# A change to a kernel

A Trainium2 kernel in raw Bass. Each change is traced through the code before it is run; then its result is given, and at the end why.

## The inputs

From the reference program:

~~~python
D_MODEL = 1024
BATCH = 1
SEQ = 256
DEPTH = 2
HEAD_DIM = 64
ROT_DIM = HEAD_DIM // 4
ROPE_THETA = 500000.0
NORM_EPS = 1e-6
NEG_INF = -1e30
MOBA_HEADS = 8
MOBA_BLOCK = 256
MOBA_TOPK = 3
MOBA_Q_CHUNK = 32
NSA_HEADS = 8
NSA_KV_HEADS = 2
NSA_GROUP = NSA_HEADS // NSA_KV_HEADS
NSA_CMP_LEN = 32
NSA_CMP_STRIDE = 16
NSA_CMP_HIDDEN = 256
NSA_SEL_BLOCK = 64
NSA_SEL_TOPK = 16
NSA_WINDOW = 512
NSA_Q_CHUNK = 32
NSA_FORCE = 1e4
DIFF_HEADS = 8
DIFF_QK_DIM = HEAD_DIM
DIFF_V_DIM = 2 * HEAD_DIM
DIFF_Q_CHUNK = 128
FFN_HIDDEN = -(-8 * D_MODEL // (3 * 256)) * 256
MOBA_W = MOBA_HEADS * HEAD_DIM
NSA_Q_W = NSA_HEADS * HEAD_DIM
NSA_KV_W = 3 * 2 * NSA_KV_HEADS * HEAD_DIM
NSA_GATE_W = 3 * NSA_HEADS
SPARSE_IN = 3 * MOBA_W + NSA_Q_W + NSA_KV_W + NSA_GATE_W
SPARSE_SPLITS = [MOBA_W, 2 * MOBA_W, 3 * MOBA_W, 3 * MOBA_W + NSA_Q_W, 3 * MOBA_W + NSA_Q_W + NSA_KV_W]
SPARSE_OUT = MOBA_W + NSA_Q_W
DIFF_OUT = DIFF_HEADS * DIFF_V_DIM
GRID_W = 64
CTX_LEN = 256
def setup_inputs(seed=0):
    out = dict(first_inputs(seed))
    for name, value in second_inputs(seed + 1).items():
        if name != "x":
            out[name + "_2"] = value
    return out
def setup_inputs(seed=0):
    import zlib
    import numpy as np
    out = dict(_drawn_inputs(seed))
    spreads = {}
    factors = {'attn_norm': 4.057,
     'moba_q_norm': 8.0,
     'moba_k_norm': 8.0,
     'nsa_q_norm': 8.0,
     'nsa_k_norm': 8.0,
     'nsa_cmp_pos': 7.296,
     'diff_q_norm': 8.0,
     'diff_k_norm': 8.0,
     'diff_out_norm': 5.885,
     'ctx_2': 4.216,
     'norm_g_2': 4.592,
     'pool_scale_2': 8.0,
     'attn_q_g_2': 28.529,
     'attn_k_g_2': 27.093,
     'final_g_2': 8.243}
    for name, (base, spread) in spreads.items():
        noise = np.random.default_rng([zlib.crc32(name.encode()), seed]).standard_normal(out[name].shape)
        drawn = base * np.exp(spread * noise) if base else spread * noise
        out[name] = __import__('jax').numpy.asarray(drawn.astype(out[name].dtype))
    for name, factor in factors.items():
        out[name] = (out[name] * factor).astype(out[name].dtype)
    return out
~~~

## The kernel

This version passes the check below. Parts that the changes do not touch are left out, as marked.

~~~python
from contextlib import ExitStack
import numpy as np
import concourse.bass as bass
from concourse import mybir
F32 = mybir.dt.float32
F32R = mybir.dt.float32r
BF16 = mybir.dt.bfloat16
I32 = mybir.dt.int32
ALU = mybir.AluOpType
ACT = mybir.ActivationFunctionType
AX = mybir.AxisListType.X
P = 128
D = 1024
S = 256
TT = S // P
# ... lines 16 to 18 left out
HD = 64
# ... lines 20 to 22 left out
EPS = 1e-6
# ... lines 24 to 30 left out
CONST_COLS = {}
# ... lines 32 to 34 left out
    CONST_COLS[_name] = (_at, _at + _n)
    _at += _n
NCONST = _at
# ... lines 38 to 81 left out
def build(nc, x, c, positions, ada_w, ada_b, attn_norm, ffn_norm, ffn_w_gate, ffn_w_up, ffn_w_down,
# ... lines 83 to 88 left out
    with stack:
        def sb(name, shape, dt=F32):
            return stack.enter_context(nc.sbuf_tensor(name, shape, dt))
        sems = {}
        def sem(name):
            if name not in sems:
                sems[name] = stack.enter_context(nc.semaphore(name))
            return sems[name]
# ... lines 97 to 101 left out
        work = sb("work", [P, 16384])
# ... lines 103 to 107 left out
        cst = sb("cst", [P, NCONST])
# ... lines 109 to 115 left out
        gains = sb("gains", [P, 8, HD])
        gains2 = sb("gains2", [P, 2, HD2])
# ... lines 118 to 122 left out
        lam_p = sb("lam_p", [P, 4, HD])
        lam_s = sb("lam_s", [P, 8])
        mark = sb("mark", [P, 4])
        stat = sb("stat", [P, 64])
        rstat = sb("rstat", [P, 64])
# ... lines 128 to 132 left out
        hbuf = sb("hbuf", [P, 2, 512])
        rowsum = sb("rowsum", [P, 48])
        rowmax = sb("rowmax", [P, 2, 4])
# ... lines 136 to 143 left out
        def const(name):
            a, b = CONST_COLS[name]
            return cst[:, a:b]
        def wk(a, n):
            return work[:, a:a + n]
# ... lines 149 to 164 left out
        KC, KS, KW, VC, MV, VS, VW, NG = 1536, 1664, 1792, 1920, 2048, 2560, 2688, 2816
# ... lines 166 to 168 left out
        kvl = wk(2048, 2048).rearrange("p (t n) -> p t n", t=TT)
        q3 = wk(4096, 2048).rearrange("p (t n) -> p t n", t=TT)
# ... lines 171 to 175 left out
        def seg(name, kind, srcs, count, width=1024):
# ... lines 177 to 181 left out
        for n, parts in enumerate(SP_PARTS):
# ... lines 183 to 206 left out
        def unit_parts(s_, i, dst):
# ... lines 208 to 211 left out
            if kind in ("row", "down"):
                parts, col = [], 0
# ... lines 214 to 232 left out
        tile0_done, quarter_done = sem("tile0_done"), sem("quarter_done")
# ... lines 234 to 240 left out
        def end_of(name):
            return by_name[name]["base"] + by_name[name]["count"] - 1
# ... lines 243 to 273 left out
        for _ in range(8):
# ... lines 275 to 284 left out
        for _ in range(4):
# ... lines 286 to 294 left out
        for _ in range(12):
# ... lines 296 to 326 left out
        act_emptied, dve_emptied = sem("act_emptied"), sem("dve_emptied")
        act_count, dve_count = [0], [0]
# ... lines 329 to 363 left out
        SPARSE_TURNS = [(0, 0, "act"), (2, 1, "dve"), (4, 3, "act"), (6, 0, "dve"),
                        (14, 4, "blocks"), (16, 5, "blocks"), (12, 3, "act"), (8, 6, "dve"), (10, 2, "act")]
        TURNED_BY = {e: [g for g, s_ in enumerate(SPARSE_TURNS) if s_[2] == e] for e in ("act", "dve")}
# ... lines 367 to 374 left out
        def att(stage):
            a = Att()
            a.n = stage
            a.scores, a.negmax, a.exps = sem(f"a{stage}_scores"), sem(f"a{stage}_negmax"), sem(f"a{stage}_exps")
# ... lines 379 to 381 left out
            a.width = 512 if stage == 3 else 384
            a.maps = 1 if stage == 1 else 2
            a.lag = 1 if stage == 3 else 2
            a.scaled = sem(f"a{stage}_scaled")
            base = {0: 12288, 1: 10240, 3: 10240}[stage]
            a.depth = 3 if stage == 0 else 2
            a.p = wk(base, 2 * a.depth * a.width).rearrange("p (b m n) -> p b m n", b=a.depth, m=2)
            base += 2 * a.depth * a.width
            if stage == 1:
                a.mix = wk(base, 2 * a.width).rearrange("p (b m n) -> p b m n", b=2, m=1)
                base += 2 * a.width
            a.pt = wk(base, 2 * a.maps * a.width).rearrange("p (b m n) -> p b m n", b=2, m=a.maps)
            a.scale = float(HD2 if stage == 3 else HD) ** -0.5
# ... lines 395 to 400 stand in the diff
            if layer == 0:
                if n == 0:
                    views = [r0[:, t, 0:1024].rearrange("p (a b d) -> p a b d", a=2, b=8) for t in range(TT)]
                else:
                    views = [r0[:, t, 1024:VC].rearrange("p (a b d) -> p a b d", a=1, b=14) for t in range(TT)]
                return views, HD, [wk(7728 + 1024 * t, 1024) for t in range(TT)], gains[:, 0:2, :] if n == 0 else None, n
            if layer == 1:
                views = [r1[:, t, 1024 * n:1024 * n + 1024].rearrange("p (a b d) -> p a b d", a=1, b=16) for t in range(TT)]
                return views, HD, [wk(6144 + 2048 * t, 1024) for t in range(TT)], gains[:, 6 + n:7 + n, :], 5 + n
            rows, gn, nh = ((kvc, 1, 4), (q3, 0, 8), (kvl, 1, 4))[n]
            views = [rows[:, t, 0:nh * P].rearrange("p (a b d) -> p a b d", a=1, b=nh) for t in range(TT)]
            return views, HD2, [wk(6144 + 1024 * t, 1024) for t in range(TT)], gains2[:, gn:gn + 1, :], 14 + n
        def squares_of(views, sq):
            a, b, d = views[0].shape[1:4]
            return [q[:, 0:a * b * d].rearrange("p (a b d) -> p a b d", a=a, b=b) for q in sq]
        block = stack.enter_context(nc.Block())
        @block.sync
        def _(sp):
            ld = sem("small_params")
            sp.dma_start(cst[:, :], consts).then_inc(ld, 16)
# ... lines 421 to 450 left out
            def small_loads():
                g = sem("gains_landed")
                rows = [moba_q_norm[0:1], moba_k_norm[0:1], nsa_q_norm[0:1], nsa_k_norm[0, 0:1], nsa_k_norm[0, 1:2],
                        nsa_k_norm[0, 2:3], diff_q_norm[0:1], diff_k_norm[0:1]]
                for n, row in enumerate(rows):
                    sp.dma_start(gains[:, n, :], row.to_broadcast([P, HD])).then_inc(g, 16)
                sp.dma_start(gains2[:, 0, :], attn_q_g_2[0:1].to_broadcast([P, HD2])).then_inc(g, 16)
                sp.dma_start(gains2[:, 1, :], attn_k_g_2[0:1].to_broadcast([P, HD2])).then_inc(g, 16)
                sp.dma_start(gain_o[:, :], diff_out_norm[0:1].to_broadcast([P, HD2])).then_inc(g, 16)
                for n in range(4):
                    sp.dma_start(lam_p[:, n, :], diff_lambda[0, n:n + 1].to_broadcast([P, HD])).then_inc(g, 16)
# ... lines 462 to 475 left out
            sp.dma_start(final_g, final_g_2.rearrange("(a n) -> a n", a=1).to_broadcast([P, D])).then_inc(sem("final_landed"), 16)
# ... lines 477 to 483 left out
        def _(act):
# ... lines 485 to 490 left out
            def link(ins):
                chained[0] += 1
                ins.then_inc(chain, 1)
                act.wait_ge(chain, chained[0])
            def split_half(u, h):
                s_ = seg_of(u)
                w = unit_width(s_)
                part = slice(h * w // 2, (h + 1) * w // 2)
                nc.scalar.activation(whi[:, u % SPLIT_SLOTS, part], raw_view("w", u)[:, part], ACT.Copy).then_inc(hi_ready, 1)
            def split_to(last):
                while split_next[0] <= min(last, UNITS - 1):
                    u = split_next[0]
                    split_next[0] += 1
                    raw_wait(act, "w", u)
                    if u >= SPLIT_SLOTS:
                        act.wait_ge(unit_done, u - SPLIT_SLOTS + 1)
                    for h in range(2):
                        split_half(u, h)
# ... lines 509 to 515 left out
            def hidden_out(s_, i):
                u = s_["base"] + i
                tag = s_["name"][2:]
                if s_["kind"] == "pair":
# ... lines 520 to 524 left out
                    nc.scalar.activation(hbuf[:, n % 2, :], ps[:, H_BANKS[i % 4], :], ACT.Silu).then_inc(hact_done, 1)
                else:
# ... lines 527 to 529 left out
                    nc.scalar.activation(hbuf[:, b, :], ps[:, H_BANKS[i % 4], :], ACT.Relu).then_inc(hact_done, 1)
                    act.wait_ge(hact_done, hid_base[tag] + i + 1)
                    at = 512 * i
                    nc.scalar.activation(hid[:, at:at + 512], hbuf[:, b, :], ACT.Square).then_inc(hid_done, 1)
# ... lines 534 to 551 left out
            def square_heads(layer, n):
                views, _, sq, _, panel = heads_of(layer, n)
                act.wait_ge(act_emptied, act_count[panel + 1])
                act.wait_ge(dve_emptied, dve_count[panel + 1])
                for v, q in zip(views, squares_of(views, sq)):
                    nc.scalar.activation(q, v, ACT.Square).then_inc(head_squares, 1)
            def row_segment(name, hold=2, heads=None, hooks=None):
                s_ = by_name[name]
                last = end_of(name)
                split_to(s_["base"] + 2)
                for i in range(s_["count"] - 1):
                    split_to(min(s_["base"] + i + 3, last + hold))
                    if i == 0 and heads is not None:
                        square_heads(*heads)
                    if hooks is not None and i in hooks:
                        hooks[i]()
            def sparse_turn(g):
                r, bank, _ = SPARSE_TURNS[g]
                act.wait_ge(sem("turned0"), g + 1)
                nc.scalar.activation(qt0[:, r:r + 2, :].rearrange("p a b -> p (a b)"), ps[:, bank, :], ACT.Copy).then_inc(sem("turn_act0"), 1)
            def panel_rows(rows, col, width):
                act.wait_ge(tile0_done, ROW_PANELS.index(panel_no[0]) + 1)
                for h in range(2):
                    w = min(512, width - 512 * h)
                    nc.scalar.activation(rows[:, 0, col + 512 * h:col + 512 * h + w], ps[:, D_BANKS[h], 0:w], ACT.Copy).then_inc(act_emptied, 1)
            def next_panel():
                panel_no[0] += 1
            def norm_rows():
# ... lines 580 to 588 left out
                def square(t, h):
                    if n > 0:
                        act.wait_ge(sem("res_ready"), 4 * RESIDUALS_BEFORE[n] - 3 + 2 * t + h)
                    nc.scalar.activation(junk[:, 2 * t + h, :], res[:, strm, t, 512 * h:512 * h + 512], ACT.Square, scale=1.0 / 32.0,
                                         accum_out=sums[:, n % 2, t, h:h + 1]).then_inc(sem("squares"), 1)
# ... lines 594 to 603 left out
                if n < len(NORMS):
                    act.wait_ge(sem("rstd0"), n + 1)
                    for h in range(2):
                        cols = slice(512 * h, 512 * h + 512)
                        nc.scalar.activation(xn[:, 0, cols], res[:, strm, 0, cols], ACT.Identity, bias=0.0, scale=rstat[:, 0:1]).then_inc(sem("xn_ready0"), 1)
# ... lines 609 to 625 left out
            def gate():
                e = gate_no[0]
                gate_no[0] += 1
                if e > 0:
                    act.wait_ge(dve_emptied, dve_count[res_panels[e - 1] + 1])
# ... lines 631 to 639 left out
            def sparse_attention():
                a = ATT[0]
                def exps(i):
                    act.wait_ge(a.negmax, i + 1)
                    if i >= a.depth:
                        act.wait_ge(a.turned, i - a.depth + 1)
                    for m in range(2):
                        for lo, hi, r in ((0, 128, 0), (128, 384, 1)):
                            ins = nc.scalar.activation(a.p[:, i % a.depth, m, lo:hi], ps[:, 2 * (i % 2) + m, lo:hi], ACT.Exp, scale=a.scale,
                                                       bias=rowmax[:, i % 2, 2 * m + r:2 * m + r + 1],
                                                       accum_out=rowsum[:, 4 * i + 2 * m + r:4 * i + 2 * m + r + 1])
                    ins.then_inc(a.exps, 1)
                def copy_pt(i):
# ... lines 653 to 655 left out
                    nc.scalar.activation(a.pt[:, i % 2, :, :], ps[:, 4:6, 0:a.width], ACT.Copy).then_inc(a.pT, 1)
# ... lines 657 to 659 left out
                for i in range(a.steps + a.lag + 1):
                    if i < a.steps:
                        exps(i)
                    if i == 2:
                        act.wait_ge(extra_used, 4 * CMP_AFTER + 4)
                        nc.scalar.activation(hide, ps[0:64, 6, 256:512], ACT.Exp, scale=-1.0).then_inc(sem("cmp_exp1"), 1)
                    if i == 6:
                        act.wait_ge(sem("cmp_shift"), 1)
                        nc.scalar.activation(cmp_s, cmp_s, ACT.Exp, scale=float(HD) ** -0.5).then_inc(sem("cmp_exp"), 1)
# ... lines 669 to 672 left out
                    if i in (8, 9):
                        split_to(end_of("in0_2") + i - 7)
            def attention(stage):
                a = ATT[stage]
                def exps(i):
                    act.wait_ge(a.negmax, i + 1)
                    if i >= 2:
                        if stage == 1:
                            act.wait_ge(a.mixed, i - 1)
                        else:
                            act.wait_ge(a.turned, i - 1)
                    for m in range(2):
                        bank = 2 * (i % 2) + m
                        if stage == 3:
                            spans = ((0, 512, 0),)
                        else:
                            spans = ((0, 128, 0), (128, 384, 1))
# ... lines 690 to 697 stand in the diff
                    if i >= 2:
                        act.wait_ge(a.pv, i - 1)
                    if stage == 1:
                        src = ps[:, 4 + i % 2, 0:a.width]
                        dst = a.pt[:, i % 2, 0, :]
                    else:
                        src = ps[:, 4:6, 0:a.width]
                        dst = a.pt[:, i % 2, :, :]
                    nc.scalar.activation(dst, src, ACT.Copy).then_inc(a.pT, 1)
                for i in range(a.steps + a.lag + 1):
                    if i < a.steps:
# ... lines 709 to 716 left out
            for n, (blk, col) in enumerate(((0, 96), (1, 104), (1, 112))):
                ins = nc.scalar.activation(cpad[:, blk, :, n // 2:n // 2 + 1], paramT[:, col:col + 8].rearrange("p (k a) -> p k a", a=1), ACT.Silu)
# ... lines 719 to 724 left out
            split_to(0)
# ... lines 726 to 729 left out
            for n, w in enumerate((1024, 1024, 792)):
                row_segment(f"in0_{n}", hold=0 if n == 2 else 2, heads=(0, n - 1) if n else None,
                            hooks={1: gate, 2: early_turns} if n == 2 else None)
                panel_rows(r0, 1024 * n, w)
                next_panel()
                if n < 2:
                    split_to(end_of(f"in0_{n}") + 3)
            for g in TURNED_BY["act"][2:]:
                sparse_turn(g)
            act.wait_ge(dve_emptied, 6)
            act.wait_ge(act_emptied, 6)
            nc.scalar.activation(gsig[:, :, :], r0[:, :, NG:SP_IN], ACT.Exp, scale=-1.0).then_inc(sem("gsig_exp"), 1)
            sparse_attention()
            row_segment("out0", hold=1)
            next_panel()
            norm(end_of("out0") + 3)
            stream("up0")
            stream("down0", hold_last=True)
            next_panel()
            norm(end_of("down0") + 3)
            for n in range(3):
                row_segment(f"in1_{n}", heads=(1, n - 1) if n else None)
                panel_rows(r1, 1024 * n, 1024)
# ... lines 753 to 760 stand in the diff
            out_turn(1)
            row_segment("out1", hold=1)
            next_panel()
            norm(end_of("out1") + 3)
            stream("up1")
            stream("down1", hold_last=True)
            next_panel()
            for s_ in range(2):
                norm(end_of("down1" if s_ == 0 else "down20") + 3)
                gate_no[0] += 1
                next_panel()
                norm(end_of(f"pool{s_}") + 3)
# ... lines 773 to 775 left out
            norm(end_of("down21") + 3)
            row_segment("kvc")
            panel_rows(kvc, 0, 1024)
            next_panel()
            norm(end_of("kvc") + 3)
            for n, (name, rows) in enumerate((("q3", q3), ("kvl", kvl))):
                row_segment(name, heads=(3, n))
                panel_rows(rows, 0, 1024)
                next_panel()
                if name == "kvl":
                    square_heads(3, 2)
                if name == "q3":
                    split_to(end_of(name) + 3)
# ... lines 789 to 800 left out
        def _(pool):
# ... lines 802 to 813 left out
            def pool_loads(name):
                lo_wait(pool, by_name[name]["base"] + by_name[name]["count"] - 1, 1)
                pool.dma_start(wk(0, 2048), pool_mats).then_inc(sem("pool_landed"), 16)
                pool.dma_start(wk(2048, D), pool_scale_2[0:1].to_broadcast([P, D])).then_inc(sem("pool_landed"), 16)
# ... lines 818 to 826 left out
        def _(dve):
# ... lines 828 to 841 left out
            def link(ins):
                need(put(ins))
            def vector_out(n=1):
                for _ in range(n):
                    g = vector_no[0]
                    vector_no[0] += 1
                    dve.wait_ge(extra_used, EXTRA.index(("ada", g, 3)) + 1)
                    dve.wait_ge(bias_landed[g % MOD_SLOTS], bias_count(g))
                    m = modrow[:, g % MOD_SLOTS, :]
                    nc.vector.tensor_tensor(m, ps[:, ADA_BANK, 0:256], m, ALU.add).then_inc(mod_rows, 1)
# ... lines 852 to 865 left out
            def split_to(last):
                while split_next[0] <= min(last, UNITS - 1):
                    u = split_next[0]
                    split_next[0] += 1
                    w = unit_width(seg_of(u))
                    for h in range(2):
                        part = slice(h * w // 2, (h + 1) * w // 2)
                        dve.wait_ge(hi_ready, 2 * u + h + 1)
                        nc.vector.tensor_tensor(wlo[:, u % SPLIT_SLOTS, part], raw_view("w", u)[:, part], whi[:, u % SPLIT_SLOTS, part].bitcast(F32),
                                                ALU.subtract).then_inc(lo_ready, 1)
            def split_hidden(s_, i):
                d = down_index(s_["base"] + i)
                dve.wait_ge(act_hi_ready, d + 1)
                nc.vector.tensor_tensor(act_lo[:, d % 2, :], hid[:, 512 * i:512 * i + 512], act_hi[:, d % 2, :].bitcast(F32), ALU.subtract).then_inc(act_lo_ready, 1)
            def hidden_out(s_, i):
# ... lines 881 to 888 left out
                nc.vector.tensor_tensor(hid[:, at:at + 512], ps[:, H_BANKS[i % 4], :], hbuf[:, n % 2, :], ALU.mult).then_inc(hid_done, 1)
# ... lines 890 to 907 left out
            def row_segment(name, hold=2, heads=None):
                s_ = by_name[name]
                last = end_of(name)
                split_to(s_["base"] + 2)
                for i in range(s_["count"]):
                    if i < s_["count"] - 1:
                        split_to(min(s_["base"] + i + 3, last + hold))
                    if heads is not None:
                        heads(i)
            def panel_rows(rows, col, width):
                dve.wait_ge(unit_done, panel_end[panel_no[0]])
                panel_no[0] += 1
                for h in range(2):
                    w = min(512, width - 512 * h)
                    nc.vector.tensor_copy(rows[:, 1, col + 512 * h:col + 512 * h + w], ps[:, D_BANKS[2 + h], 0:w]).then_inc(dve_emptied, 1)
            def half_sum(t):
# ... lines 924 to 926 left out
                nc.vector.tensor_scalar(root[:, 2 + t:3 + t], sums[:, n % 2, t, 0:1], EPS, None, ALU.add).then_inc(sem("half_sum"), 1)
            def residual(strm, follow=True):
# ... lines 929 to 941 left out
                for t in range(TT):
                    for h in range(2):
# ... lines 944 to 950 left out
                        nc.vector.tensor_tensor(tmp[:, t, cols], ps[:, D_BANKS[q], :], gate_b[:, cols], ALU.mult).then_inc(dve_emptied, 1)
                        dve.wait_ge(dve_emptied, dve_count[n] + q + 1)
                        nc.vector.tensor_tensor(res[:, strm, t, cols], res[:, strm, t, cols], tmp[:, t, cols], ALU.add).then_inc(sem("res_ready"), 1)
                dve.wait_ge(sem("res_ready"), 4 * gate_no[0])
            def rsqrt(n):
                x, y, z = stat[:, 0:n], rstat[:, 0:n], nwt[:, 0:n]
                link(nc.vector.tensor_scalar(nwt_i[:, 0:n], stat[:, 0:n].bitcast(I32), 1, None, ALU.logical_shift_right))
                link(nc.vector.tensor_scalar(rstat[:, 0:n].bitcast(I32), nwt_i[:, 0:n], -1.0, float(0x5F3759DF), ALU.mult, ALU.add))
                nc.vector.tensor_scalar(x, x, -0.5, None, ALU.mult)
                for _ in range(3):
                    link(nc.vector.tensor_tensor(z, y, y, ALU.mult))
                    link(nc.vector.tensor_tensor(z, z, x, ALU.mult))
                    link(nc.vector.scalar_tensor_tensor(out=y, in0=z, scalar=1.5, in1=y, op0=ALU.add, op1=ALU.mult))
# ... lines 964 to 994 left out
            def norm_columns():
                n = norm_no[0] - 1
                strm, l, f = NORMS[n]
                if n in PLAIN:
                    s_ = (n - 4) // 2
                    dve.wait_ge(sem("pool_landed"), 32 * (s_ + 1))
                    for h in range(2):
                        dve.wait_ge(gate_psum, 2 * (4 + 2 * s_) + h + 1)
                        nc.vector.tensor_tensor(gate_b[:, 512 * h:512 * h + 512], ps[:, D_BANKS[h], :], wk(2048 + 512 * h, 512), ALU.mult).then_inc(sem("pool_gate"), 1)
# ... lines 1004 to 1008 left out
                def low(ks):
                    assert ks.stop - ks.start <= 2
                    nc.vector.tensor_tensor(hT_lo[:, ks, :], full[:, ks, :], hT_hi[:, ks, :].bitcast(F32), ALU.subtract).then_inc(sem("hT_ready"), 1)
# ... lines 1012 to 1025 left out
            def head_norm(layer, h, parts):
                views, width, sq, g, _ = heads_of(layer, h)
                a, b = views[0].shape[1], views[0].shape[2]
                nh = a * b
                n = TT * nh
                def total(t):
                    return nc.vector.tensor_reduce(stat[:, t * nh:(t + 1) * nh], sq[t][:, 0:nh * width].rearrange("p (h d) -> p h d", h=nh), AX, ALU.add)
                def scaled(t):
                    r = rstat[:, t * nh:(t + 1) * nh].rearrange("p (a b c) -> p a b c", a=a, b=b).to_broadcast([P, a, b, width])
                    return nc.vector.tensor_tensor(views[t], views[t], r, ALU.mult)
                def gained(t):
                    if g is None:
                        q = r0[:, t, 1024:KC].rearrange("p (a b d) -> p a b d", a=1, b=8)
                        k = r0[:, t, KC:VC].rearrange("p (a b d) -> p a b d", a=3, b=2)
                        nc.vector.tensor_tensor(q, q, gains[:, 2:3, :].rearrange("p a (c d) -> p a c d", c=1).to_broadcast([P, 1, 8, width]), ALU.mult)
                        return nc.vector.tensor_tensor(k, k, gains[:, 3:6, :].rearrange("p a (c d) -> p a c d", c=1).to_broadcast([P, 3, 2, width]), ALU.mult)
                    return nc.vector.tensor_tensor(views[t], views[t], g.rearrange("p a (c d) -> p a c d", c=1).to_broadcast([P, a, b, width]), ALU.mult)
                for part in parts:
                    if part == 0:
                        dve.wait_ge(head_squares, TT * (HEADS.index((layer, h)) + 1))
                        total(0)
                        link(total(1))
                    elif part == 1:
                        link(nc.vector.tensor_scalar(stat[:, 0:n], stat[:, 0:n], 1.0 / width, EPS, ALU.mult, ALU.add))
                        rsqrt(n)
                        link(scaled(0))
                    elif part == 2:
                        scaled(1)
                        link(gained(0))
                    else:
                        link(gained(1))
                return views
            def rotate(views, cos, sin, tmp, half):
                for v, c_, s_, z in zip(views, cos, sin, tmp):
                    a, b = v.shape[1], v.shape[2]
                    x1, x2 = v[:, :, :, 0:half], v[:, :, :, half:2 * half]
                    cb, sb_ = c_.to_broadcast([P, a, b, half]), s_.to_broadcast([P, a, b, half])
                    zz = [z[:, n * a * b * half:(n + 1) * a * b * half].rearrange("p (a b d) -> p a b d", a=a, b=b) for n in range(4)]
                    nc.vector.tensor_tensor(zz[0], x1, cb, ALU.mult)
                    nc.vector.tensor_tensor(zz[1], x2, sb_, ALU.mult)
                    nc.vector.tensor_tensor(zz[2], x2, cb, ALU.mult)
                    link(nc.vector.tensor_tensor(zz[3], x1, sb_, ALU.mult))
                    nc.vector.tensor_tensor(x1, zz[0], zz[1], ALU.subtract)
                    ins = nc.vector.tensor_tensor(x2, zz[2], zz[3], ALU.add)
                link(ins)
# ... lines 1071 to 1076 left out
            def sparse_turn(g):
                r, bank, _ = SPARSE_TURNS[g]
# ... lines 1079 to 1082 left out
            def compression_blocks():
                posT = paramT[:, 64:96].rearrange("p (s k c e) -> p s k c e", s=2, c=1, e=1)
                for s_ in range(2):
                    dve.wait_ge(sem("turned0"), 5 + s_)
                    src = ps[:, 4 + s_, :].rearrange("p (g n k a) -> p k g n a", g=2, k=8, a=2)
                    for kh in range(2):
                        dst = blk[:, s_, 8 * kh:8 * kh + 8, 0:30].rearrange("p k (g n) -> p k g n", g=2)
                        nc.vector.tensor_tensor(dst, src[:, :, :, kh:kh + NCMP, 0],
                                                posT[:, s_, 8 * kh:8 * kh + 8].to_broadcast([P, 8, 2, NCMP]), ALU.add).then_inc(sem("cmp_blocks"), 1)
            def compression(i):
# ... lines 1093 to 1103 left out
                elif i == 4:
                    dve.wait_ge(sem("cmp_kv"), 1)
                    for m in range(2):
                        rows = slice(64 * m, 64 * m + 64)
                        nc.vector.tensor_copy(kcs[rows, 16 * m:16 * m + NCMP], ps[rows, ADA_BANK, 128 + NCMP * m:128 + NCMP * (m + 1)]).then_inc(sem("cmp_k_sb"), 1)
                    nc.vector.tensor_copy(vcr[0:NCMP, :], ps[0:NCMP, ADA_BANK, 256:384]).then_inc(sem("cmp_v_sb"), 1)
                elif i == 5:
# ... lines 1111 to 1114 left out
                    nc.vector.tensor_tensor(flat, flat, cmp_m[:, :].rearrange("p (h c) -> p h c", c=1).to_broadcast([P, 16, 16]), ALU.subtract).then_inc(sem("cmp_shift"), 1)
                elif i == 6:
                    dve.wait_ge(sem("cmp_vrep"), 1)
                    nc.vector.tensor_tensor(vbd, ps[:, ADA_BANK, 0:128].rearrange("p (c x) -> p c x", c=1).to_broadcast([P, 4, P]),
                                            const("headmask").rearrange("p (j x) -> p j x", j=4), ALU.mult).then_inc(sem("cmp_vbd"), 1)
# ... lines 1120 to 1129 left out
                    nc.vector.tensor_tensor(flat, flat, cmp_m[:, :].rearrange("p (h c) -> p h c", c=1).to_broadcast([P, 16, 16]), ALU.mult).then_inc(sem("cmp_p"), 1)
# ... lines 1131 to 1133 left out
            def sparse_attention():
                a = ATT[0]
                def maxima(i):
# ... lines 1137 to 1143 left out
                    nc.vector.tensor_scalar(rowmax[:, i % 2, :], rowmax[:, i % 2, :], -a.scale, None, ALU.mult).then_inc(a.negmax, 1)
                def scale(i):
# ... lines 1146 to 1156 left out
                def out_lo(i):
                    k = pair_of(i)
                    dve.wait_ge(sem("out_hi0"), k + 1)
                    nc.vector.tensor_tensor(hT_lo[:, k, :], ps[:, 6, 0:S], hT_hi[:, k, :].bitcast(F32), ALU.subtract).then_inc(sem("out_lo0"), 1)
                for i in range(a.steps + a.lag + 2):
# ... lines 1162 to 1165 left out
                    if i == 0:
# ... lines 1167 to 1171 left out
                        link(nc.vector.tensor_scalar(gsig[:, :, :], gsig[:, :, :], 1.0, None, ALU.add))
# ... lines 1173 to 1175 left out
                    if 1 <= i <= a.steps:
                        scale(i - 1)
                    compression(i)
                    if i == 15:
                        columns(0, 1)
                    if i in (8, 9):
                        split_to(end_of("in0_2") + i - 7)
            def attention(stage):
                a = ATT[stage]
                def maxima(i):
                    dve.wait_ge(a.scores, i + 1)
                    b = 2 * (i % 2)
                    if i >= 2:
# ... lines 1189 to 1195 stand in the diff
                        link(nc.vector.tensor_reduce(mx[:, :, 1], ps[:, b:b + 2, 128:384], AX, ALU.max))
                        nc.vector.tensor_scalar(rowmax[:, i % 2, :], rowmax[:, i % 2, :], -a.scale, None, ALU.mult).then_inc(a.negmax, 1)
                def mix(i):
                    dve.wait_ge(a.exps, i + 1)
                    if i >= 2:
                        dve.wait_ge(a.turned, i - 1)
                    cf = coef[:, i % 2, :]
                    link(nc.vector.reciprocal(cf, rowsum[:, 4 * i:4 * i + 4]))
                    link(nc.vector.tensor_scalar(cf[:, 2:4], cf[:, 2:4], lam_s[:, 4:5], None, ALU.mult))
                    for lo, hi, r in ((0, 128, 0), (128, 384, 1)):
                        ins = nc.vector.tensor_scalar(a.mix[:, i % 2, 0, lo:hi], a.p[:, i % 2, 1, lo:hi], cf[:, 2 + r:3 + r], None, ALU.mult)
                    link(ins)
                    for lo, hi, r in ((0, 128, 0), (128, 384, 1)):
                        ins = nc.vector.scalar_tensor_tensor(out=a.mix[:, i % 2, 0, lo:hi], in0=a.p[:, i % 2, 0, lo:hi], scalar=cf[:, r:r + 1],
                                                             in1=a.mix[:, i % 2, 0, lo:hi], op0=ALU.mult, op1=ALU.subtract)
                    ins.then_inc(a.mixed, 1)
                def take(i):
                    dve.wait_ge(a.pv, i + 1)
                    if stage == 1:
# ... lines 1215 to 1217 left out
                        o2 = hbuf[:, i % 2, 0:2 * P].rearrange("p (t d) -> p t d", t=TT)
                        link(nc.vector.tensor_tensor(o2, o, o, ALU.mult))
                        nc.vector.tensor_reduce(stat[:, TT * i:TT * i + TT], o2, AX, ALU.add)
                    else:
                        cf = coef[:, i % 2, 0:2]
                        link(nc.vector.reciprocal(cf, rowsum[:, 2 * i:2 * i + 2]))
                        nc.vector.tensor_tensor(q3[:, :, i * P:(i + 1) * P], ps[:, 6, 0:256].rearrange("p (t d) -> p t d", t=TT),
                                                cf.rearrange("p (t c) -> p t c", c=1).to_broadcast([P, TT, P]), ALU.mult).then_inc(a.taken, 1)
# ... lines 1226 to 1235 left out
            def out_turn(stage):
                for b in range(4):
                    dve.wait_ge(sem(f"out_hi{stage}"), b + 1)
                    nc.vector.tensor_tensor(hT_lo[:, 2 * b:2 * b + 2, :], ps[:, H_BANKS[b], :].rearrange("p (k n) -> p k n", k=2),
                                            hT_hi[:, 2 * b:2 * b + 2, :].bitcast(F32), ALU.subtract).then_inc(sem(f"out_lo{stage}"), 1)
            nc.vector.memset(params[:, :], 0.0).then_inc(sem("params_zero"), 1)
            nc.vector.memset(zero16[:, :], 0.0).then_inc(hid_done, 2)
            nc.vector.memset(mark[:, :], 0.0).then_inc(hact_done, 2)
            nc.vector.memset(cpad[:, :, :, :], 0.0)
            nc.vector.memset(modrow[:, :, :], 0.0).then_inc(sem("modrow_zero"), 1)
            nc.vector.memset(lam_s[:, :], 0.0).then_inc(sem("zeros_set"), 1)
            dve.wait_ge(sem("small_params"), 128)
            nc.vector.tensor_copy(ident_r[:, :], ident)
            nc.vector.tensor_copy(causal_r[:, :], const("causal")).then_inc(sem("cst_r"), 1)
# ... lines 1250 to 1270 left out
            nc.vector.memset(mark[:, 2:3], 0.0).then_inc(sem("angles"), 1)
# ... lines 1272 to 1279 left out
            def heads0(n, parts):
# ... lines 1281 to 1283 left out
                views = head_norm(0, n, parts)
                if 3 in parts:
                    rotate([v[:, :, :, 0:16] for v in views], cosv, sinv, rot0, 8)
                    nc.vector.memset(mark[:, 1:2], 0.0).then_inc(sem("heads0"), 1)
            def panel_work(n, i):
# ... lines 1289 to 1291 left out
                elif n == 1:
# ... lines 1293 to 1300 left out
            for n, w in enumerate((1024, 1024, 792)):
                row_segment(f"in0_{n}", hold=0 if n == 2 else 2, heads=lambda i: panel_work(n, i))
                panel_rows(r0, 1024 * n, w)
                if n == 1:
                    vector_out()
                if n < 2:
                    split_to(end_of(f"in0_{n}") + 3)
            sparse_attention()
            row_segment("out0", hold=1)
            residual(0)
            norm(end_of("out0") + 3)
            stream("up0")
# ... lines 1313 to 1318 stand in the diff
                if i == 3:
                    rotate([v[:, :, :, 0:16] for v in views], cosv, sinv, [z[:, 0:512] for z in rot1], 8)
            for n in range(3):
                row_segment(f"in1_{n}", heads=(lambda i: heads1(n - 1, i) if i < 3 else None) if n else None)
                panel_rows(r1, 1024 * n, 1024)
                if n < 2:
# ... lines 1325 to 1340 stand in the diff
            n = TT * ATT[1].steps
            link(nc.vector.tensor_scalar(stat[:, 0:n], stat[:, 0:n], 1.0 / HD2, EPS, ALU.mult, ALU.add))
            rsqrt(n)
            for h in range(ATT[1].steps):
                for t in range(TT):
                    o = r1[:, t, h * P:(h + 1) * P]
                    ins = nc.vector.scalar_tensor_tensor(out=o, in0=o, scalar=rstat[:, TT * h + t:TT * h + t + 1], in1=gain_o[:, :], op0=ALU.mult, op1=ALU.mult)
                if h % 2 == 1:
                    ins.then_inc(sem("rows1"), 1)
            out_turn(1)
            row_segment("out1", hold=1)
            residual(0)
            norm(end_of("out1") + 3)
# ... lines 1354 to 1359 stand in the diff
                    columns(2, 1)
                residual(s_)
                norm(end_of(f"pool{s_}") + 3)
                stream(f"up2{s_}")
                stream(f"down2{s_}", hold_last=True)
                residual(s_, follow=s_ == 1)
            norm(end_of("down21") + 3)
# ... lines 1367 to 1392 stand in the diff
            columns(3, 1)
            out_turn(3)
            row_segment("out3", hold=1)
            residual(0)
            norm(end_of("out3") + 3, 0)
            stream("up3")
            stream("down3")
            residual(0)
            norm_rows()
            dve.wait_ge(sem("rstd0"), len(NORMS) + 1)
            dve.wait_ge(sem("final_landed"), 16)
            for t in range(TT):
                for h in range(2):
                    cols = slice(512 * h, 512 * h + 512)
                    nc.vector.scalar_tensor_tensor(out=xn[:, t, cols], in0=res[:, 0, t, cols], scalar=rstat[:, t:t + 1], in1=final_g[:, cols],
                                                   op0=ALU.mult, op1=ALU.mult).then_inc(sem("out_ready"), 1)
        @block.tensor
        def _(pe):
# ... lines 1411 to 1421 left out
            def fed_wait(k):
                if fed[0] is not None and k in fed[0][2]:
                    if k == 1 and fed[0][3] is not None:
                        fed[0][3]()
                    pe.wait_ge(fed[0][0], fed[0][1] + fed[0][2].index(k) + 1)
# ... lines 1427 to 1462 left out
            def emptied(n, t):
# ... lines 1464 to 1467 left out
                if t == 0:
                    if act_count[n]:
                        pe.wait_ge(act_emptied, act_count[n])
                    if PANEL_KIND[n - 1] == "res":
                        pe.wait_ge(dve_emptied, dve_count[n])
                elif dve_count[n]:
                    pe.wait_ge(dve_emptied, dve_count[n])
            def row_segment(name, hook=None):
                s_ = by_name[name]
                n = panel_no[0]
                panel_no[0] += 1
                w = s_["width"]
                for i in range(4):
                    u = s_["base"] + i
                    res_kind = PANEL_KIND[n] == "res"
                    for t, h, kk in BY_TILE if i == 0 or i == 3 and not res_kind else BY_QUARTER if i == 3 else BY_K:
                        k = 2 * i + kk
                        if t == 0 and h == 0:
                            fed_wait(k)
                            unit_wait(u, kk)
                        if k == 0 and h == 0:
                            emptied(n, t)
                            if name == "out0" and t == 1:
                                pe.wait_ge(sem("out_lo0"), KT)
                        wd = min(512, w - 512 * h)
                        c0 = kk * w + 512 * h
                        ins = three(ps[:, D_BANKS[2 * t + h], 0:wd], hT_hi[:, k, t * P:(t + 1) * P], hT_lo[:, k, t * P:(t + 1) * P],
                                    whi[:, u % SPLIT_SLOTS, c0:c0 + wd], wlo[:, u % SPLIT_SLOTS, c0:c0 + wd], k == 0, k == KT - 1)
                        if k == KT - 1 and res_kind and (t, h) != (1, 1):
                            ins.then_inc(quarter_done, 1)
                        if k == KT - 1 and not res_kind and (t, h) == (0, 1):
                            ins.then_inc(tile0_done, 1)
                    ins.then_inc(unit_done, 1)
                    if hook is not None:
                        hook(i)
                fed[0] = None
# ... lines 1504 to 1619 left out
            def attention(stage):
# ... lines 1621 to 1624 left out
                def scores(i):
# ... lines 1626 to 1631 left out
                    else:
                        for m in range(2):
                            mm(ps[:, banks[m], 0:256], ident_r[:, :], causal_r[:, :], start=True, stop=False, skip_group_check=True)
                        for at, tq, tk in ((0, 0, 0), (1, 1, 1), (2, 1, 0)):
                            for m in range(2):
                                q, k, _ = operands(i, m)
# ... lines 1638 to 1654 left out
                def values(i):
# ... lines 1656 to 1664 left out
                    else:
                        for m in range(a.maps):
                            _, _, v = operands(i, m)
# ... lines 1668 to 1685 left out
            def sparse_turn(g):
                r, bank, _ = SPARSE_TURNS[g]
# ... lines 1688 to 1702 left out
            def compression(i):
# ... lines 1704 to 1741 left out
                elif i == 6:
                    pe.wait_ge(sem("cmp_shift"), 1)
                    mm(ps[:, ADA_BANK, 0:128], const("spread")[0:NCMP, :], vcr[0:NCMP, :], start=True, stop=True).then_inc(sem("cmp_vrep"), 1)
# ... lines 1745 to 1820 left out
            def out_turn(stage):
                rows = out_rows[stage]
# ... lines 1823 to 1862 left out
            pe.wait_ge(sem("heads1"), 1)
# ... lines 1864 to 1908 left out
            pe.wait_ge(sem("heads3"), 1)
# ... lines 1910 to 1937 left out
~~~

## The check

Each version is built for the chip and then run in the instruction-level simulator with its race detector on. The run must end, and the outputs must be finite and agree with the reference within bounds. A version can fail by a data race, a semaphore race, a deadlock, NaN or inf, wrong values, a read of memory that it has not written, or a refusal by the build. The simulator fills memory that was never written with NaN and refuses most reads of bytes that still belong to an earlier tile.

## Change 1, to the kernel above

~~~diff
--- before.py
+++ after.py
@@ -395,6 +395,9 @@
             return a
         ATT = {n: att(n) for n in (0, 1, 3)}
         out_rows = {1: r1, 3: q3}
+        turn_q = cst[:, CONST_COLS["headmask"][0]:CONST_COLS["headmask"][1]].rearrange("p (f t b d) -> p f t b d", f=4, t=TT, b=2)
+        turn_k = gains[:, :, :].rearrange("p (f t) (b d) -> p f t b d", f=4, b=2)
+        q_scale = rstat[:, 48:64]
         HEADS = [(0, 0), (0, 1), (1, 0), (1, 1), (3, 0), (3, 1), (3, 2)]
         head_squares = sem("head_squares")
         def heads_of(layer, n):
@@ -690,8 +693,9 @@
                         for lo, hi, r in spans:
                             col = 4 * i + 2 * m + r if stage != 3 else 2 * i + m
                             bias = rowmax[:, i % 2, 2 * m + r:2 * m + r + 1] if stage != 3 else rowmax[:, i % 2, m:m + 1]
+                            scale = q_scale[:, 8 * m + i:8 * m + i + 1] if stage == 3 else a.scale
                             ins = nc.scalar.activation(a.p[:, i % 2, m, lo:hi], ps[:, bank, lo:hi], ACT.Exp, bias=bias,
-                                                       scale=a.scale, accum_out=rowsum[:, col:col + 1])
+                                                       scale=scale, accum_out=rowsum[:, col:col + 1])
                     ins.then_inc(a.exps, 1)
                 def copy_pt(i):
                     act.wait_ge(a.turned, i + 1)
@@ -753,8 +757,9 @@
                 next_panel()
                 if n < 2:
                     split_to(end_of(f"in1_{n}") + 3)
-            act.wait_ge(sem("lam_sum"), 1)
-            nc.scalar.activation(lam_s[:, 2:4], lam_s[:, 0:2], ACT.Exp).then_inc(sem("lam_exp"), 1)
+                if n == 0:
+                    act.wait_ge(sem("lam_sum"), 1)
+                    nc.scalar.activation(lam_s[:, 2:4], lam_s[:, 0:2], ACT.Exp).then_inc(sem("lam_exp"), 1)
             gate()
             turns(1)
             attention(1)
@@ -1189,7 +1194,8 @@
                         dve.wait_ge(a.exps, i - 1)
                     if stage == 3:
                         link(nc.vector.tensor_reduce(rowmax[:, i % 2, 0:2], ps[:, b:b + 2, :], AX, ALU.max))
-                        nc.vector.tensor_scalar(rowmax[:, i % 2, 0:2], rowmax[:, i % 2, 0:2], -a.scale, None, ALU.mult).then_inc(a.negmax, 1)
+                        nc.vector.scalar_tensor_tensor(out=rowmax[:, i % 2, 0:2], in0=rowmax[:, i % 2, 0:2], scalar=-1.0,
+                                                       in1=q_scale[:, i:i + 9:8], op0=ALU.mult, op1=ALU.mult).then_inc(a.negmax, 1)
                     else:
                         mx = rowmax[:, i % 2, :].rearrange("p (m r) -> p m r", r=2)
                         nc.vector.tensor_reduce(mx[:, :, 0], ps[:, b:b + 2, 0:128], AX, ALU.max)
@@ -1313,6 +1319,10 @@
             stream("down0", hold_last=True)
             residual(0)
             norm(end_of("down0") + 3)
+            lp = lam_p[:, :, :].rearrange("p (a b) d -> p a b d", b=2)
+            lt = hbuf[:, 0, 0:128].rearrange("p (a d) -> p a d", a=2)
+            link(nc.vector.tensor_tensor(lt, lp[:, :, 0, :], lp[:, :, 1, :], ALU.mult))
+            nc.vector.tensor_reduce(lam_s[:, 0:2], lt, AX, ALU.add).then_inc(sem("lam_sum"), 1)
             rot1 = [wk(10240 + 1024 * t, 1024) for t in range(TT)]
             def heads1(n, i):
                 views = head_norm(1, n, (i,))
@@ -1325,16 +1335,12 @@
                     split_to(end_of(f"in1_{n}") + 3)
                 if n:
                     heads1(n - 1, 3)
+            nc.vector.memset(mark[:, 1:2], 0.0).then_inc(sem("heads1"), 1)
             vector_out()
-            lp = lam_p[:, :, :].rearrange("p (a b) d -> p a b d", b=2)
-            lt = hbuf[:, 0, 0:128].rearrange("p (a d) -> p a d", a=2)
-            link(nc.vector.tensor_tensor(lt, lp[:, :, 0, :], lp[:, :, 1, :], ALU.mult))
-            nc.vector.tensor_reduce(lam_s[:, 0:2], lt, AX, ALU.add).then_inc(sem("lam_sum"), 1)
             dve.wait_ge(sem("lam_exp"), 1)
             link(nc.vector.tensor_tensor(lam_s[:, 4:5], lam_s[:, 2:3], lam_s[:, 3:4], ALU.subtract))
             link(nc.vector.tensor_scalar(lam_s[:, 4:5], lam_s[:, 4:5], LAM_INIT, None, ALU.add))
             link(nc.vector.tensor_scalar(gain_o[:, :], gain_o[:, :], 1.0 - LAM_INIT, None, ALU.mult))
-            nc.vector.memset(mark[:, 1:2], 0.0).then_inc(sem("heads1"), 1)
             turns(1)
             attention(1)
             columns(1, 1)
@@ -1354,6 +1360,11 @@
             stream("up1")
             stream("down1", hold_last=True)
             residual(0)
+            for n, table in ((0, turn_q), (1, turn_k)):
+                g = gains2[:, n, :].rearrange("p (c b s d) -> p c b s d", c=1, b=2, s=2)
+                for f, (trig_, part) in enumerate((("ax_cos", 0), ("ax_sin", 1), ("ax_cos", 1), ("ax_sin", 0))):
+                    nc.vector.tensor_tensor(table[:, f], const(trig_).rearrange("p (t b d) -> p t b d", t=TT, b=2),
+                                            g[:, :, :, part, :].to_broadcast([P, TT, 2, 32]), ALU.mult)
             for s_ in range(2):
                 norm(end_of("down1" if s_ == 0 else "down20") + 3)
                 if s_ == 0:
@@ -1367,26 +1378,47 @@
             row_segment("kvc")
             panel_rows(kvc, 0, 1024)
             norm(end_of("kvc") + 3)
-            acos = [const("ax_cos").rearrange("p (t a b d) -> p t a b d", t=TT, a=1, b=2)[:, t] for t in range(TT)]
-            asin = [const("ax_sin").rearrange("p (t a b d) -> p t a b d", t=TT, a=1, b=2)[:, t] for t in range(TT)]
-            rot3 = [wk(8192 + 2048 * t, 2048) for t in range(TT)]
-            def heads3(n, parts):
-                views = head_norm(3, n, parts)
-                if n > 0 and 3 in parts:
-                    nh = views[0].shape[2]
-                    rows = q3 if n == 1 else kvl
-                    rv = [rows[:, t, 0:nh * P].rearrange("p (a b d) -> p a b d", a=nh, b=2) for t in range(TT)]
-                    rotate(rv, acos, asin, [z[:, 0:nh * 256] for z in rot3], 32)
-            for n, (name, rows) in enumerate((("q3", q3), ("kvl", kvl))):
-                row_segment(name, heads=lambda i: heads3(n, range(i, min(i + 1, 3))))
-                panel_rows(rows, 0, 1024)
-                if name == "q3":
-                    split_to(end_of(name) + 3)
-                heads3(n, (3,))
-            heads3(2, range(2))
+            def turned_heads(n, t):
+                rows, nh, table = ((q3, 8, turn_q), (kvl, 4, turn_k))[n - 1]
+                v = rows[:, t, 0:nh * P].rearrange("p (a b d) -> p a b d", a=nh, b=2)
+                x1, x2 = v[:, :, :, 0:32], v[:, :, :, 32:64]
+                by = [table[:, f, t:t + 1].to_broadcast([P, nh, 2, 32]) for f in range(4)]
+                zz = [wk(8192 + 2048 * t + 512 * f, nh * 64).rearrange("p (a b d) -> p a b d", a=nh, b=2) for f in range(4)]
+                for f, x in enumerate((x1, x2, x2, x1)):
+                    ins = nc.vector.tensor_tensor(zz[f], x, by[f], ALU.mult)
+                link(ins)
+                dve.wait_ge(head_squares, TT * HEADS.index((3, n)) + t + 1)
+                nc.vector.tensor_tensor(x1, zz[0], zz[1], ALU.subtract)
+                return nc.vector.tensor_tensor(x2, zz[2], zz[3], ALU.add)
+            def roots(n):
+                views, width, sq, _, _ = heads_of(3, n)
+                nh = views[0].shape[2]
+                dve.wait_ge(head_squares, TT * (HEADS.index((3, n)) + 1))
+                for t in range(TT):
+                    ins = nc.vector.tensor_reduce(stat[:, t * nh:(t + 1) * nh], sq[t][:, 0:nh * width].rearrange("p (h d) -> p h d", h=nh), AX, ALU.add)
+                link(ins)
+                link(nc.vector.tensor_scalar(stat[:, 0:TT * nh], stat[:, 0:TT * nh], 1.0 / width, EPS, ALU.mult, ALU.add))
+                rsqrt(TT * nh)
+            def heads3(i):
+                if i < 2:
+                    turned_heads(1, i)
+                elif i == 2:
+                    roots(1)
+                    link(nc.vector.tensor_scalar(q_scale, rstat[:, 0:16], ATT[3].scale, None, ALU.mult))
+            row_segment("q3", heads=lambda i: head_norm(3, 0, range(i, min(i + 1, 3))))
+            panel_rows(q3, 0, 1024)
+            split_to(end_of("q3") + 3)
+            head_norm(3, 0, (3,))
+            row_segment("kvl", heads=heads3)
+            panel_rows(kvl, 0, 1024)
+            turned_heads(2, 0)
+            link(turned_heads(2, 1))
             vector_out()
-            heads3(2, range(2, 4))
-            nc.vector.memset(mark[:, 1:2], 0.0).then_inc(sem("heads3"), 1)
+            roots(2)
+            for t in range(TT):
+                k = kvl[:, t, 0:512].rearrange("p (h d) -> p h d", h=4)
+                ins = nc.vector.tensor_tensor(k, k, rstat[:, 4 * t:4 * t + 4].rearrange("p (h c) -> p h c", c=1).to_broadcast([P, 4, P]), ALU.mult)
+            ins.then_inc(sem("heads3"), 1)
             vector_out()
             turns(3)
             attention(3)
~~~

### Trace

1. The diff, in order.
   - New views: `turn_q` over `cst` columns of `headmask`, `turn_k` over all of `gains`, `q_scale = rstat[:, 48:64]`.
   - ACT `exps`: stage 3 takes a per-partition `scale` from `q_scale`.
   - ACT: the `lam_sum` wait and the `lam_exp` activation move to after panel `in1_0`.
   - DVE `maxima`: stage 3 negates the maximum and multiplies by `q_scale[:, i:i+9:8]`.
   - DVE: the lambda products (`lam_p`, `hbuf`, `lam_s`) move to after `norm(end_of("down0") + 3)`.
   - DVE: the `heads1` increment moves ahead of `vector_out()`.
   - DVE: after the residual of `down1`, the tables `turn_q` and `turn_k` are written.
   - DVE: `heads3` is rewritten with `turned_heads` (scratch `wk(8192..12288)`, `q3`, `kvl`, `head_squares`), `roots`, and a final scaling of the `kvl` keys carrying `heads3`.

2. View shapes. `headmask` is read as `"p (j x) -> p j x", j=4` against `[P, 4, P]`, so it has 512 columns; `turn_q` needs 4·2·2·32 = 512. `gains` is 8·64, split as f=4, t=2, b=2, d=32. Both fit.
   Are old contents still needed? The printed read of `headmask` is the `vbd` product in layer 0. `gains` is read in `head_norm` for layers 0 and 1. Both are DVE reads long before `down1`. Left-out lines could hold another reader; none is printed.

3. `q_scale` columns 48 to 63. The largest `head_norm` count is TT·16 = 32, attention 1 uses TT·8 = 16, and norms use columns 0 and 1. `roots(2)` rewrites columns 0 to 7 only, so `q_scale` survives to attention 3.
   Index: `rstat` is laid out t·8 + h, and ACT reads 8·m + i. In stage 3, `take` multiplies the (t d) result by the reciprocal of `rowsum[:, 2*i:2*i+2]`, and `exps` writes column 2·i + m, so m is the query tile. For i=7 the DVE slice 7:16:8 gives columns 7 and 15, two values against two maxima. A `[P, 1]` pointer scale on ACTIVATE is legal per the Trainium skill's ScalarE page.

4. Arithmetic of the tables. The view `g` has shape [P,1,2,2,32]. f=0 is cos·g1, f=1 sin·g2, f=2 cos·g2, f=3 sin·g1, matched to x1, x2, x2, x1. Then x1' = z0 − z1 and x2' = z2 + z3, which is gain followed by rotation. The per-head root is one factor per head and row, so it commutes with the rotation; for q it moves into the exponent scale and the negated maximum. The root is positive, so the maximum is preserved. Values are sound.

5. Lambda move. Is `hbuf[:, 0, 0:128]` free after `down0`? The pair form has DVE read `hbuf` for its own product in `up0`, and `down0` consumes `hid` after that. DVE issues `lam_sum` before `row_segment("in1_0")`, and ACT waits for it after panel 0, so no cycle arises. DVE's later `wait_ge(sem("lam_exp"), 1)` precedes its reads of `lam_s[:, 2:4]`. The wait that covers `lam_p` lies in left-out lines, so its full count cannot be confirmed.

6. `heads1` earlier. The preceding `heads1(n - 1, 3)` ends with `rotate`, whose last act is `link(ins)`, so the rotated rows are complete. Can PE now write `ADA_BANK` while `vector_out` reads it? The old code had a `vector_out()` directly after the `heads3` increment and before `turns(3)`, with the same shared `turns`/`attention` code. PE's bank lines for stage 1 are left out. The printed stage-3 PV read uses bank 6 and the scores use 0 to 3. No conflict is shown.

7. `turned_heads(1, t)` in panel `kvl`. It reads `q3[:, t]` before its `head_squares` wait. Tile 0 of `q3` is written by ACT:
   `nc.scalar.activation(rows[:, 0, ...], ps[:, D_BANKS[h], 0:w], ACT.Copy).then_inc(act_emptied, 1)`.
   Does anything order that write before DVE's read? After `panel_rows(q3, 0, 1024)` both engines run `split_to(end_of("q3") + 3)`. ACT's segment loop, with hold 2, has already split up to end+2, so unit end+3 is split after its panel copy. DVE waits `hi_ready` for 2·(end+3)+2. ACT's queue is FIFO, and the passing `exps` likewise signals four activations through the last one. Therefore q3 tile 0 is ordered.
   The writes back, x1 and x2, follow `wait_ge(head_squares, TT * 5 + t + 1)`, that is 11 for t=0 and 12 for t=1, one per ACT square. The in-place update is safe from ACT's reads.

8. Square scratch `wk(6144..8192)`. ACT's squares for (3,1) wait on `dve_emptied` of `q3`, which follows DVE's linked total of (3,0) at i=0. Squares for (3,2) wait on `dve_emptied` of `kvl`, which follows `roots(1)` at i=2. The scratch at 8192 to 12287 does not overlap it: t=1, f=3 ends at 8192+2048+1536+512 = 12288.

9. `turned_heads(2, 0)`. DVE issues, in order: `row_segment("kvl", heads=heads3)`, `panel_rows(kvl, 0, 1024)`, `turned_heads(2, 0)`. Its first instructions are
   `ins = nc.vector.tensor_tensor(zz[f], x, by[f], ALU.mult)`
   with x in `kvl[:, 0, 0:512]`. Who writes those bytes? ACT's `panel_rows(kvl, 0, 1024)`, h=0, after waiting `tile0_done`, with an increment on `act_emptied`.
   What has DVE waited on by then?
   - `hi_ready` in the kvl segment: at i=2 the bound is min(base+5, last+2) = last+2. ACT splits those units inside its own segment loop, before its panel copy.
   - DVE `panel_rows`: `dve.wait_ge(unit_done, panel_end[panel_no[0]])`, a PE count. PE finishes its last unit without waiting for ACT to empty the same panel.
   - `head_squares` ≥ 12 from `roots(1)`: squares of the earlier panel.
   Is there a post-panel `split_to`, as for q3? On ACT it stands under `if name == "q3"`; the new DVE text has none after kvl.
   The first wait that covers ACT's copy is `dve.wait_ge(head_squares, TT * HEADS.index((3, n)) + t + 1)` = 13, placed after `link(ins)`, hence after the four multiplies have read the rows.

10. The old code had this wait at the front: `head_norm` part 0 begins with `dve.wait_ge(head_squares, ...)` before reading rows. The rewrite moved it behind the multiplies and kept it only for the write back. Tile 1 differs: DVE itself copied it, with linked instructions between, and the 13 wait also precedes it.
    So ACT's write of `kvl[:, 0, 0:512]` and DVE's read of it have no happens-before path in the printed code, on any schedule. Usually ACT will have finished, since `tile0_done` precedes `unit_done`; the Trainium skill states that engines synchronise only through semaphores, so timing is not an order.

11. Remaining places: `roots(2)` waits 14 before reading the squares, `rsqrt` ends linked, and the last key product carries `heads3` after the first. The scaled keys are in order. `scalar_tensor_tensor` with a constant scalar and a strided `[P, 2]` in1 has the same form as calls already present.

12. Ranking: the unordered read of `kvl` tile 0 is the only fault found; it is independent of schedule for a detector that follows semaphores. The values would probably come out right, so the forecast is a data race on SBUF between ACT's panel copy and DVE's rotation multiplies.

Verdict before the run: it fails with a data race (chance of passing: 8 in 100).

### Result

The version failed with a data race.

~~~text
RaceCondition: Single-core race (core 0)
READ(work) without proper synchronization with prior op WRITE(work) which is Activation instruction #845, but this READ is only synchronized with Activation instructions through #844.
Prior Instruction I-2481 : ACT Activation wait:S[tile0_done]>=9 out=[dt.float32@work_set+2048:[[16384, 128], [1, 512]]] in=[dt.float32@ps_set+2048:[[4096, 128], [1, 512]], 0, 1, 0] func=ActivationFunctionType.Copy  update:S[act_emptied]++1
[cut]
~~~

## Trying a fix

Step 9 found this fault. Activation #845, writing work_set+2048 on `tile0_done` >= 9, is the first `kvl` tile 0 copy. The unnamed READ is `turned_heads(2, 0)`, covered only through #844. A front wait on `act_emptied` orders it, for `q3` too, and keeps the multiplies beside the squares.

~~~diff
--- before.py
+++ after.py
@@ -1383,4 +1383,5 @@
                 v = rows[:, t, 0:nh * P].rearrange("p (a b d) -> p a b d", a=nh, b=2)
                 x1, x2 = v[:, :, :, 0:32], v[:, :, :, 32:64]
+                dve.wait_ge(act_emptied, act_count[15 + n])
                 by = [table[:, f, t:t + 1].to_broadcast([P, nh, 2, 32]) for f in range(4)]
                 zz = [wk(8192 + 2048 * t + 512 * f, nh * 64).rearrange("p (a b d) -> p a b d", a=nh, b=2) for f in range(4)]
~~~

`square_heads` uses panel 14 + n and waits for `act_count[panel + 1]`, so `act_count[15 + n]` counts both ACT copies of `q3` or `kvl`. Those copies need only PE's `tile0_done`, so no cycle arises; later increments follow on ACT. The later `head_squares` wait still guards the write back. What remains is a second fault hidden behind this first message, in the tables or in left-out lines, which looks unlikely. Chance of passing: 87 in 100.

The patched version passed the check.

The pass confirms that the missing edge was the wait on ACT's copies; it shows nothing more about a chip, where the patched version was not run. The patch cures the fault and leaves the multiplies free to overlap the squares. For `q3` the wait adds a direct edge to an order that step 7 had already found. That `act_count[15 + n]` counts both copies rests on left-out lines, though `square_heads` uses the same index.

## Why change 1 failed

The deciding rule, which the Trainium skill states (Trainium Architecture — The Big Picture), is that engines synchronize only through semaphores. Before the change, `head_norm` part 0 waited on `head_squares` before any read of the rows, and ACT's squares had themselves waited on `act_emptied`. A chip could read stale rows too, though ACT has a head start; this was not run.

The trace in hindsight. Step 9 decided it and step 10 gave the lost wait. Recounted: 11 and 12 for `q3`, 13 for the first `kvl` square, 12 from `roots(1)`, scratch end 12288; all hold.

Step 11 has no support in the printed code for "has the same form as calls already present": the printed constant-scalar call in `rsqrt` takes `in1=y`, contiguous `rstat[:, 0:n]`, not a step of 8. The patched version keeps the new call, so the build accepts it.

Steps 2, 5 and 6 rested partly on left-out lines (other readers of `headmask` and `gains`, the wait for `lam_p`, PE's stage 1 banks). The patched version retains all three edits and passes, which settles those doubts for the check only, not for the chip.

To carry over. When a rewrite moves work ahead of a wait, list every tile that the work reads or writes. For each, find an order already in force, on another engine usually a wait already passed, that covers its last writer and, where the work writes the tile, its earlier readers too; in PSUM, also where the work only reads, cover other engines' earlier reads of the same bank and quadrant. A later wait protecting the write-back does not protect the earlier reads.
